# A change to a kernel

A Trainium2 kernel in Tile. Each change is traced through the code before it is run; then its result is given, and at the end why.

## The inputs

From the reference program:

~~~python
D_MODEL = 1024
BATCH = 1
SEQ = 512
DEPTH = 1
HG_HEADS = 8
HG_DK = 128
HG_DV = 128
HG_WIDTH = HG_HEADS * HG_DK
HG_VWIDTH = HG_HEADS * HG_DV
HG_CHUNK = 64
NSA_HEADS = 16
NSA_KV = 4
NSA_GROUP = NSA_HEADS // NSA_KV
NSA_DH = 64
NSA_WIDTH = NSA_HEADS * NSA_DH
NSA_KVW = NSA_KV * NSA_DH
CMP_LEN = 32
CMP_STRIDE = 16
CMP_HIDDEN = 256
SEL_BLOCK = 64
SEL_TOPK = 16
WINDOW = 512
Q_BLOCK = 64
ROPE_THETA = 500000.0
ROPE_DIM = NSA_DH // 4
D_FF = 4 * D_MODEL
PLE_DIM = 256
EPS = 1e-6
NEG = -1e30
IN_SIZES = [HG_WIDTH, HG_WIDTH, HG_VWIDTH, HG_VWIDTH,
            NSA_WIDTH, 6 * NSA_KVW, 3 * NSA_HEADS,
            D_MODEL, D_MODEL]
N_IN = int(sum(IN_SIZES))
SPLIT_POINTS = [int(v) for v in np.cumsum(IN_SIZES)[:-1]]
kernel_name = "hybrid_hgrn2_nsa_sandwich_block"
_drawn_inputs = setup_inputs
def setup_inputs(seed: int = 0) -> dict:
    key = jax.random.key(seed)
    k = jax.random.split(key, 24)
    f32 = jnp.float32
    nrm = lambda kk, shape, sc: jax.random.normal(kk, shape, f32) * sc
    gain = lambda kk, n: 1.0 + 0.05 * jax.random.normal(kk, (DEPTH, n), f32)
    return {
        "x": nrm(k[0], (BATCH, SEQ, D_MODEL), 1.0),
        "p": nrm(k[1], (DEPTH, BATCH, SEQ, PLE_DIM), 1.0),
        "w_in": nrm(k[2], (DEPTH, D_MODEL, N_IN), D_MODEL ** -0.5),
        "w_branch_a": nrm(k[3], (DEPTH, HG_VWIDTH, D_MODEL), HG_VWIDTH ** -0.5),
        "w_branch_b": nrm(k[4], (DEPTH, NSA_WIDTH, D_MODEL), NSA_WIDTH ** -0.5),
        "w_out": nrm(k[5], (DEPTH, D_MODEL, D_MODEL), D_MODEL ** -0.5),
        "norm_pre_mix": gain(k[6], D_MODEL),
        "norm_post_mix": gain(k[7], D_MODEL),
        "norm_pre_mlp": gain(k[8], D_MODEL),
        "norm_post_mlp": gain(k[9], D_MODEL),
        "hg_lb_logits": nrm(k[10], (DEPTH + 1, HG_WIDTH), 0.5),
        "hg_gnorm": gain(k[11], HG_DV),
        "cmp_pe_k": nrm(k[12], (DEPTH, CMP_LEN, NSA_DH), 0.1),
        "cmp_pe_v": nrm(k[13], (DEPTH, CMP_LEN, NSA_DH), 0.1),
        "cmp_wk1": nrm(k[14], (DEPTH, CMP_LEN * NSA_DH, CMP_HIDDEN), (CMP_LEN * NSA_DH) ** -0.5),
        "cmp_wk2": nrm(k[15], (DEPTH, CMP_HIDDEN, NSA_DH), CMP_HIDDEN ** -0.5),
        "cmp_wv1": nrm(k[16], (DEPTH, CMP_LEN * NSA_DH, CMP_HIDDEN), (CMP_LEN * NSA_DH) ** -0.5),
        "cmp_wv2": nrm(k[17], (DEPTH, CMP_HIDDEN, NSA_DH), CMP_HIDDEN ** -0.5),
        "w_up": nrm(k[18], (DEPTH, D_MODEL, D_FF), D_MODEL ** -0.5),
        "w_down": nrm(k[19], (DEPTH, D_FF, D_MODEL), D_FF ** -0.5),
        "w_ple": nrm(k[20], (DEPTH, PLE_DIM, D_MODEL), PLE_DIM ** -0.5),
        "w_ple_gate": nrm(k[21], (DEPTH, D_MODEL, D_MODEL), D_MODEL ** -0.5),
        "norm_ple": gain(k[22], D_MODEL),
    }
def setup_inputs(seed=0):
    import zlib
    import numpy as np
    out = dict(_drawn_inputs(seed))
    spreads = {}
    factors = {'cmp_pe_k': 8.0}
    for name, (base, spread) in spreads.items():
        noise = np.random.default_rng([zlib.crc32(name.encode()), seed]).standard_normal(out[name].shape)
        drawn = base * np.exp(spread * noise) if base else spread * noise
        out[name] = jnp.asarray(drawn.astype(out[name].dtype))
    for name, factor in factors.items():
        out[name] = (out[name] * factor).astype(out[name].dtype)
    return out
~~~

## The kernel

This version passes the check below.

~~~python
from contextlib import ExitStack
import concourse.bass as bass
import concourse.tile as tile
from concourse import mybir
from concourse._compat import with_exitstack
import concourse._compat as _compat
def _warn_once_fixed(msg, *args, **kwargs):
    pass
_compat.warn_once_per_call_stack = _warn_once_fixed
_compat.log.warn_once_per_call_stack = _warn_once_fixed
try:
    import concourse.bass as _b
    _b.log.warn_once_per_call_stack = _warn_once_fixed
except Exception:
    pass
FT = mybir.dt.float32
FR = mybir.dt.float32r
BF = mybir.dt.bfloat16
U8 = mybir.dt.uint8
AF = mybir.ActivationFunctionType
OP = mybir.AluOpType
AX = mybir.AxisListType
PSUM = bass.MemoryType.PSUM
DRAM = bass.MemoryType.DRAM
T = 512
D = 1024
NT = 4
NK = 8
EPS = 1e-6
HG = 8
LEVELS = [1, 2, 4, 8, 16, 32, 64]
C_KC, C_VC, C_KS, C_VS, C_KW, C_VW = (5120 + 256 * i for i in range(6))
C_NQ, C_GATE, C_GA, C_GB = 4096, 6656, 6704, 7728
@with_exitstack
def hybrid_layer(ctx: ExitStack, tc: tile.TileContext, x, p, w_in, w_branch_a, w_branch_b, w_out,
                 norm_pre_mix, norm_post_mix, norm_pre_mlp, norm_post_mlp, hg_lb_logits, hg_gnorm,
                 cmp_pe_k, cmp_pe_v, cmp_wk1, cmp_wk2, cmp_wv1, cmp_wv2, w_up, w_down, w_ple,
                 w_ple_gate, norm_ple, c_ident, c_rope, c_masks, c_causal, c_cmask, out):
    nc = tc.nc
    pe, act, dve, pool, sp = nc.tensor, nc.scalar, nc.vector, nc.gpsimd, nc.sync
    x, p, out = x[0], p[0, 0], out[0]
    w_in, w_branch_a, w_branch_b, w_out = w_in[0], w_branch_a[0], w_branch_b[0], w_out[0]
    w_up, w_down, w_ple, w_ple_gate = w_up[0], w_down[0], w_ple[0], w_ple_gate[0]
    cmp_pe, cmp_w1, cmp_w2 = ((cmp_pe_k[0], cmp_pe_v[0]), (cmp_wk1[0], cmp_wv1[0]),
                              (cmp_wk2[0], cmp_wv2[0]))
    const = ctx.enter_context(tc.tile_pool(name="const", bufs=1))
    wpool = [tc.alloc_tile_pool(name="wts", bufs=3, side="right")]
    scr = ctx.enter_context(tc.tile_pool(name="scr", bufs=1, space=DRAM))
    def row_bcast(ap, n):
        return bass.AP(tensor=ap.tensor, offset=ap.offset, ap=[[0, 128], [1, n]])
    def k_rows(w, r0, nk, c0, n):
        return w[r0:r0 + nk * 128, c0:c0 + n].rearrange("(k p) c -> p k c", p=128)
    ident = const.tile([128, 128], FT, name="ident")
    identr = const.tile([128, 128], FR, name="identr")
    identb = const.tile([128, 128], BF, name="identb")
    half = const.tile([128, 4], FT, name="half")
    dve.memset(half, -0.5)
    def split(hi, lo, src, lo_eng=None):
        act.copy(hi, src)
        (lo_eng or dve).tensor_sub(lo, src, hi)
    rec, marks = [], []
    def mark(m, w=1.0):
        marks.append((m.ins, w + (marks[-1][1] if marks else 0.0)))
    def spread(scale=1.0):
        n = len(rec)
        for i, ins in enumerate(rec):
            pos = i / n * scale * marks[-1][1] if marks else 0
            after = next((a for a, w in marks if w >= pos), None)
            if after is not None and i:
                tc.add_manual_dep(ins, after.name, mybir.DependencyInfo(
                    mybir.DependencyClass.NoSync, mybir.DependencyReason.DATA), reason="spread")
        rec.clear()
        marks.clear()
    def mm3(ps, lh, ll, rh, rl, first, last):
        rec.append(pe.matmul(ps, lh, rh, start=first, stop=False).ins)
        pe.matmul(ps, lh, rl, start=False, stop=False)
        pe.matmul(ps, ll, rh, start=False, stop=last)
    lo_eng = [dve]
    wcount = [0]
    def weights(parts, shape):
        a, b = shape
        wts = wpool[wcount[0] % len(wpool)]
        wcount[0] += 1
        raw = wts.tile([128, 1024], FT, name="raw", tag="raw", bufs=2 if wts is wpool[0] else 1)[:, :a * b].rearrange(
            "p (a b) -> p a b", a=a)
        for src, (p0, p1), (a0, a1), (c0, c1) in parts:
            sp.dma_start(raw[p0:p1, a0:a1, c0:c1], src)
        hi = wts.tile([128, 1024], FR, name="whi", tag="whi")[:, :a * b].rearrange(
            "p (a b) -> p a b", a=a)
        lo = wts.tile([128, 1024], FR, name="wlo", tag="wlo")[:, :a * b].rearrange(
            "p (a b) -> p a b", a=a)
        split(hi, lo, raw, lo_eng[0])
        return hi, lo
    def w_simple(w, r0, nk, c0, n):
        return weights([(k_rows(w, r0, nk, c0, n), (0, 128), (0, nk), (0, n))], (nk, n))
    def job_t(w, c0, mov, psp, m=128):
        hi, lo = w_simple(w, 0, NK, c0, m)
        ps = psp.tile([128, 512], FT, name="ps", tag="main")
        for k in range(NK):
            mm3(ps[:m], hi[:, k], lo[:, k], mov[0][:, k], mov[1][:, k], k == 0, k == NK - 1)
        return ps
    def job_n(chunks, stat, psp, evac):
        for t in range(NT):
            ps = psp.tile([128, 512], FT, name="ps", tag="main")
            for k in range(NK):
                hi, lo = chunks[k // 4]
                s = slice(t * 128, t * 128 + 128)
                pe_first, pe_last = k == 0, k == NK - 1
                o = ps[:, :256]
                rec.append(pe.matmul(o, stat[0][:, k, s], hi[:, k % 4], start=pe_first, stop=False).ins)
                pe.matmul(o, stat[0][:, k, s], lo[:, k % 4], start=False, stop=False)
                pe.matmul(o, stat[1][:, k, s], hi[:, k % 4], start=False, stop=pe_last)
            evac(t, ps[:, :256])
    def n_chunks(w, cols):
        res = []
        for r in range(2):
            parts, c = [], 0
            for c0, n in cols:
                parts.append((k_rows(w, r * 512, 4, c0, n), (0, 128), (0, 4), (c, c + n)))
                c += n
            res.append(weights(parts, (4, c)))
        return res
    def rstd(dst, ss, eps, pool_):
        m = pool_.tile(list(ss.shape), FT, name="ms", tag="ms")
        dve.tensor_scalar(m, ss, 1.0 / D, eps, op0=OP.mult, op1=OP.add)
        pool.tensor_tensor(dst, m, half[:, :ss.shape[1]], op=OP.pow)
    def transpose4(psp, srcs, tag="tr"):
        ps = psp.tile([128, 512], FT, name="tr", tag=tag)
        for i, s in enumerate(srcs):
            pe.transpose(ps[:, i * 128:(i + 1) * 128], s, ident)
        return ps
    ut_pool = tc.alloc_tile_pool(name="ut", reuse_waits="tile", bufs=1)
    uh = ut_pool.tile([128, NK, 512], FR, name="uh")
    ul = ut_pool.tile([128, NK, 512], FR, name="ul")
    mainp = tc.alloc_tile_pool(name="mainp", reuse_waits="tile", bufs=2, space=PSUM)
    with tc.tile_pool(name="pre", reuse_waits="tile", bufs=2) as pre, \
            tc.tile_pool(name="prep", reuse_waits="tile", bufs=2, space=PSUM) as prep:
        xs = [pre.tile([128, D], FT, name="xt", bufs=4) for _ in range(NT)]
        wn = pre.tile([8, 128], FT, name="wn", bufs=1)
        wcol = pre.tile([128, 8], FT, name="wcol", bufs=1)
        sp.dma_start(xs[0], x[0:128])
        sp.dma_start(ident, c_ident)
        sp.dma_start(wn, norm_pre_mix[0].rearrange("(k c) -> k c", c=128))
        first_chunks = n_chunks(w_in, [(C_KS, 128), (C_VS, 128)])
        for t in range(1, NT):
            sp.dma_start(xs[t], x[t * 128:(t + 1) * 128])
        act.copy(identr, ident)
        dve.tensor_copy(identb, ident)
        pw_ = prep.tile([128, 512], FT, name="tr", tag="tr")
        pe.transpose(pw_[:, :8], wn, ident[:8, :8])
        dve.tensor_copy(wcol, pw_[:, :8])
        for t in range(NT):
            sq = pre.tile([128, D], FT, name="sq")
            ss = pre.tile([128, 1], FT, name="ss")
            rs = pre.tile([128, 1], FT, name="rs")
            act.activation(sq, xs[t], AF.Square, accum_out=ss)
            rstd(rs, ss, EPS, pre)
            un = pre.tile([128, D], FT, name="un")
            dve.tensor_scalar(un, xs[t], rs, None, op0=OP.mult)
            for g in range(2):
                ps = transpose4(prep, [un[:, (4 * g + i) * 128:(4 * g + i + 1) * 128] for i in range(4)])
                for i in range(4):
                    k = 4 * g + i
                    src, s = ps[:, i * 128:i * 128 + 128], slice(t * 128, t * 128 + 128)
                    act.activation(uh[:, k, s], src, AF.Copy, scale=wcol[:, k:k + 1])
                    dve.scalar_tensor_tensor(ul[:, k, s], src, wcol[:, k:k + 1], uh[:, k, s].bitcast(FT),
                                             op0=OP.mult, op1=OP.subtract)
    gA_d = scr.tile([8, 128, 512], FT, name="gA_d")
    gB_d = scr.tile([8, 128, 512], FT, name="gB_d")
    yh_d = scr.tile([128, 8, 512], FT, name="yh_d")
    yl_d = scr.tile([128, 8, 512], FT, name="yl_d")
    def gate_tanh(c0, dst, pl, m0, m1):
        for m in range(m0, m1):
            pb = job_t(w_in, c0 + m * 128, (uh, ul), mainp)
            tg = pl.tile([128, 512], FT, name="gt", tag="gt")
            act.activation(tg, pb, AF.Tanh, scale=0.5)
            act.dma_start(dst[m], tg)
    ns_keep = tc.alloc_tile_pool(name="nsk", reuse_waits="tile", bufs=1, side="right")
    bd = ns_keep.tile([128, 4, 64], FT, name="bd")
    pool.memset(bd, 0.0)
    vch = ns_keep.tile([128, 4, 128], FR, name="vch")
    gate = ns_keep.tile([128, NT, 48], FT, name="gate")
    cmask = ns_keep.tile([128, NT, 32], FT, name="cmask")
    sp.dma_start(cmask, c_cmask.rearrange("(t p) n -> p t n", p=128))
    valid = ns_keep.tile([128, NT], FT, name="valid")
    dve.memset(valid, 1.0)
    dve.tensor_scalar(valid[:, 0:1], cmask[:, 0, 0:1], 0.0, None, op0=OP.is_equal)
    rope = ns_keep.tile([128, NT, 32], FT, name="rope")
    sp.dma_start(rope, c_rope.rearrange("(t p) n -> p t n", p=128))
    causal = ns_keep.tile([128, 128], BF, name="causal")
    cf = ns_keep.tile([128, 128], FT, name="cf")
    sp.dma_start(cf, c_causal)
    dve.tensor_copy(causal, cf)
    cp = tc.alloc_tile_pool(name="cp", reuse_waits="tile", bufs=1)
    prp = tc.alloc_tile_pool(name="prp", reuse_waits="tile", bufs=2, space=PSUM)
    def main_ps():
        return mainp.tile([128, 512], FT, name="ps", tag="main")
    def cmp_ps():
        return prp.tile([128, 512], FT, name="cps", tag="cp")
    pets = []
    for b in range(2):
        pet = cp.tile([128, 16], FT, name=f"pet{b}")
        pen = cp.tile([16, 128], FT, name="pen")
        sp.dma_start(pen, cmp_pe[b].rearrange("(j two) d -> j (two d)", two=2))
        pp = cmp_ps()
        pe.transpose(pp[:, :16], pen, ident[:16, :16])
        act.copy(pet, pp[:, :16])
        pets.append(pet)
    def cmp_load(b):
        kcd = [cp.tile([128, 512], FT, name=f"kcd{g}", bufs=2) for g in range(4)]
        for gp in range(2):
            ps = job_t(w_in, (C_KC, C_VC)[b] + gp * 128, (uh, ul), mainp)
            for j in range(2):
                src = ps[j * 64:j * 64 + 64]
                act.copy(kcd[2 * gp + j][0:64], src)
                dve.tensor_copy(kcd[2 * gp + j][64:128, 0:511], src[:, 1:512])
        return kcd
    def cmp_core(b, kcd):
        pet = pets[b]
        ph = cmp_ps()
        for a in range(2):
            xh = cp.tile([128, 8, 4, 32], FR, name="xh", bufs=2)
            xl = cp.tile([128, 8, 4, 32], FR, name="xl", bufs=2)
            for g in range(4):
                xf = cp.tile([128, 8, 32], FT, name="xf", bufs=2)
                pool.memset(xf[:, :, 31:32], 0.0)
                kv = kcd[g].rearrange("p (n j two) -> p j n two", j=8, two=2)
                dve.tensor_add(xf[:, :, 0:31], kv[:, :, a:a + 31, 0],
                               pet[:, 8 * a:8 * a + 8, None].to_broadcast([128, 8, 31]))
                split(xh[:, :, g], xl[:, :, g], xf)
            for c in range(2):
                hi, lo = w_simple(cmp_w1[b], (2 * a + c) * 512, 4, 0, 256)
                for k in range(4):
                    J = 4 * c + k
                    mm3(ph[:, :256], xh[:, J].rearrange("p g n -> p (g n)"),
                        xl[:, J].rearrange("p g n -> p (g n)"), hi[:, k], lo[:, k],
                        a == 0 and J == 0, a == 1 and J == 7)
        return ph
    def cmp_out(b, ph):
        hx = cp.tile([128, 256], FT, name="hx")
        act.copy(hx, ph[:, :256])
        ht = cp.tile([128, 256], FT, name="ht")
        act.activation(ht, hx, AF.Square)
        dve.tensor_scalar(ht, ht, 0.044715, 1.0, op0=OP.mult, op1=OP.add)
        dve.tensor_mul(ht, ht, hx)
        act.activation(ht, ht, AF.Tanh, scale=0.7978845608028654)
        dve.scalar_tensor_tensor(ht, ht, 1.0, hx, op0=OP.add, op1=OP.mult)
        pt = cmp_ps()
        for i in range(2):
            pe.transpose(pt[:, i * 128:i * 128 + 128], ht[:, i * 128:i * 128 + 128], ident)
        hT = cp.tile([128, 2, 128], FT, name="hT")
        act.copy(hT, pt[:, :256].rearrange("p (a b) -> p a b", a=2))
        w2 = cp.tile([128, 2, 128], FT, name="w2")
        for i in range(2):
            sp.dma_start(w2[:, :, i * 64:i * 64 + 64],
                         cmp_w2[b].rearrange("(k p) c -> p k c", p=128))
        po = cmp_ps()
        if b == 0:
            for i in range(2):
                pe.matmul(po[:, :128], w2[:, i], hT[:, i], start=(i == 0), stop=(i == 1))
            pov = po[:, :128].rearrange("p (g n) -> p g n", g=4)
            for j in range(2):
                act.activation(bd[j * 64:j * 64 + 64, :, j * 32:j * 32 + 32],
                               pov[j * 64:j * 64 + 64], AF.Copy, scale=0.5)
        else:
            for g in range(4):
                for i in range(2):
                    pe.matmul(po[:32, g * 64:g * 64 + 64], hT[:, i, g * 32:g * 32 + 32],
                              w2[:, i, 0:64], start=(i == 0), stop=(i == 1))
            vc = cp.tile([32, 4, 64], FT, name="vc")
            act.activation(vc, po[:32, :256].rearrange("p (g d) -> p g d", g=4), AF.Copy, scale=0.5)
            for r in range(0, 128, 32):
                act.copy(vch[r:r + 32, :, 0:64], vc)
                dve.tensor_sub(vch[r:r + 32, :, 64:128], vc, vch[0:32, :, 0:64])
    def gate_job():
        pg = job_t(w_in, C_GATE, (uh, ul), mainp, m=48)
        gt = cp.tile([48, 512], FT, name="gt")
        act.activation(gt, pg[:48], AF.Tanh, scale=0.5)
        pp = cmp_ps()
        for t in range(NT):
            pe.transpose(pp[:, t * 48:t * 48 + 48], gt[:, t * 128:t * 128 + 128], ident[:48, :48])
        dve.tensor_scalar(gate, pp[:, :192].rearrange("p (t n) -> p t n", t=4), 1.0, None, op0=OP.add)
        dve.tensor_mul(gate[:, :, 0:16], gate[:, :, 0:16],
                       valid[:, :, None].to_broadcast([128, 4, 16]))
    ns = tc.alloc_tile_pool(name="ns", reuse_waits="tile", bufs=2, side="right")
    def rope_apply(xn, t, H):
        c = rope[:, t, None, 0:16].to_broadcast([128, H, 16])
        s1 = rope[:, t, None, 16:24].to_broadcast([128, H, 8])
        s2 = rope[:, t, None, 24:32].to_broadcast([128, H, 8])
        a = ns.tile([128, H, 16], FT, name="ra", tag=f"ra{H}")
        b = ns.tile([128, H, 16], FT, name="rb", tag=f"rb{H}")
        pool.tensor_mul(a, xn[:, :, 0:16], c)
        pool.tensor_mul(b[:, :, 0:8], xn[:, :, 8:16], s1)
        pool.tensor_mul(b[:, :, 8:16], xn[:, :, 0:8], s2)
        pool.tensor_add(a, a, b)
        return a
    trp = [prp, "tr"]
    def tr_r(srcs):
        ps = trp[0].tile([128, 512], FR, name="trr", tag=trp[1])
        for i, s in enumerate(srcs):
            pe.transpose(ps[:, i * 128:(i + 1) * 128], s, identr)
        return ps
    def kv_job(pr, ck, cv, kdst, vdst, chunks=None):
        KH, KL, V = [], [], vdst
        st = ns.tile([128, 2, NT, 2, 128], FR, name="stage", bufs=1)
        hn, ln = st[:, 0], st[:, 1]
        def evac(t, ps):
            kn = ns.tile([128, 2, 64], FT, name="knat")
            act.copy(kn, ps[:, 0:128].rearrange("p (g d) -> p g d", g=2))
            ra = rope_apply(kn, t, 2)
            dve.tensor_copy(kn[:, :, 0:16], ra)
            k2 = kn[:, :, None, :].to_broadcast([128, 2, 2, 64])
            h2 = hn[:, t].rearrange("p g (a d) -> p g a d", a=2)
            act.copy(h2, k2)
            dve.tensor_sub(ln[:, t].rearrange("p g (a d) -> p g a d", a=2), k2, h2)
            for j in range(2):
                s = ps[:, 128 + j * 64:192 + j * 64]
                split(V[j][:, t, 0:64], V[j][:, t, 64:128], s)
        job_n(chunks or n_chunks(w_in, [(ck + pr * 128, 128), (cv + pr * 128, 128)]),
              (uh, ul), mainp, evac)
        for j in range(2):
            for src, dst, e in ((hn, KH, 0), (ln, KL, 1)):
                ps = tr_r([src[:, t, j] for t in range(NT)])
                kt = kdst[2 * j + e]
                if e:
                    act.copy(kt, ps.bitcast(FT))
                else:
                    dve.tensor_copy(kt, ps)
                dst.append(kt)
        return KH, KL, V
    def q_job(g):
        return q_rest(*q_main(g))
    def q_main(g):
        qsn = ns.tile([128, NT, 4, 128], FR, name="stage", bufs=1)
        qn = ns.tile([128, NT, 256], FT, name="qn", bufs=1)
        def evac(t, ps):
            act.activation(qn[:, t], ps, AF.Copy, scale=0.125)
            q4 = qn[:, t].rearrange("p (h d) -> p h d", h=4)
            ra = rope_apply(q4, t, 4)
            act.copy(qsn[:, t, :, 0:16], ra)
            act.copy(qsn[:, t, :, 16:64], q4[:, :, 16:64])
            dve.tensor_sub(qsn[:, t, :, 64:80], ra, qsn[:, t, :, 0:16])
            dve.tensor_sub(qsn[:, t, :, 80:128], q4[:, :, 16:64], qsn[:, t, :, 16:64])
        job_n(n_chunks(w_in, [(C_NQ + g * 256, 256)]), (uh, ul), mainp, evac)
        return qsn, qn
    def q_rest(qsn, qn):
        qs = [ns.tile([128, 512], FR, name="qs", tag="qs", bufs=8) for _ in range(4)]
        for h in range(4):
            ps = tr_r([qsn[:, t, h] for t in range(NT)])
            if h % 2:
                act.copy(qs[h], ps.bitcast(FT))
            else:
                dve.tensor_copy(qs[h], ps)
        qt = []
        for i in range(2):
            ps = trp[0].tile([128, 512], FT, name="trq", tag=trp[1])
            for t in range(NT):
                pe.transpose(ps[:, t * 128:t * 128 + 128], qn[:, t, i * 128:i * 128 + 128], ident)
            qq = ns.tile([128, 512], FT, name="qt", bufs=2)
            act.copy(qq, ps)
            qt.append(qq)
        return qs, qt
    def cmp_soft(g, qt):
        pc = trp[0].tile([128, 512], FT, name="pc", tag=trp[1])
        for t in range(NT):
            for i in range(2):
                o = t * 128 + i * 64
                pe.matmul(pc[:, o:o + 64], qt[i][:, t * 128:t * 128 + 128], bd[:, g],
                          start=True, stop=True)
        sc = ns.tile([128, NT, 4, 32], FT, name="sc")
        dve.tensor_add(sc, pc.rearrange("p (t h n) -> p t h n", t=4, h=4),
                       cmask[:, :, None, :].to_broadcast([128, NT, 4, 32]))
        s3 = sc.rearrange("p t h n -> p (t h) n")
        mx = ns.tile([128, 16], FT, name="cmx")
        dve.tensor_reduce(mx, s3, axis=AX.X, op=OP.max)
        dve.tensor_sub(s3, s3, mx[:, :, None].to_broadcast([128, 16, 32]))
        act.activation(s3, s3, AF.Exp)
        sm = ns.tile([128, 16], FT, name="csm")
        dve.tensor_reduce(sm, s3, axis=AX.X, op=OP.add)
        rc = ns.tile([128, 16], FT, name="crc")
        dve.reciprocal(rc, sm)
        dve.tensor_mul(rc.rearrange("p (t h) -> p t h", t=4), rc.rearrange("p (t h) -> p t h", t=4),
                       gate[:, :, 4 * g:4 * g + 4])
        pool.tensor_mul(s3, s3, rc[:, :, None].to_broadcast([128, 16, 32]))
        return sc
    def cmp_probs(sc):
        chl = []
        for t in range(NT):
            pct = trp[0].tile([128, 512], FT, name="pct", tag=trp[1])
            for h in range(4):
                pe.transpose(pct[:32, h * 128:h * 128 + 128], sc[:, t, h], ident)
            if t % 2 == 0:
                chl.append(ns.tile([128, 512], FR, name="chl", bufs=4))
            o, c = t % 2 * 64, chl[-1]
            act.copy(c[o:o + 32], pct[:32])
            dve.tensor_sub(c[o + 32:o + 64], pct[:32], c[o:o + 32])
        return chl
    def attend(g, qs, chl, kvs):
        P2, j = divmod(g, 2)
        def scores(t, br):
            KH, KL, V = kvs[br]
            q, nk = slice(t * 128, t * 128 + 128), (t + 1) * 128
            Ps, sums = [], at.tile([128, 4], FT, name="sums", bufs=4)
            for h in range(4):
                ps = nsp.tile([128, 512], FT, name="ps_s", tag="sc")
                pe.matmul(ps[:, :nk], qs[h][:, q], KH[j][:, :nk], start=True, stop=False)
                pe.matmul(ps[:, :nk], qs[h][:, q], KL[j][:, :nk], start=False, stop=False)
                mark(pe.matmul(ps[:, nk - 128:nk], identb, causal, start=False, stop=True), nk / 512)
                nm = at.tile([128, 1], FT, name="nm", bufs=6)
                dve.tensor_reduce(nm, ps[:, :nk], axis=AX.X, op=OP.max, negate=True)
                pt = at.tile([128, 512], FT, name="P", bufs=8)
                act.activation(pt[:, :nk], ps[:, :nk], AF.Exp, bias=nm, accum_out=sums[:, h:h + 1])
                Ps.append(pt)
            r = at.tile([128, 4], FT, name="r", bufs=4)
            dve.reciprocal(r, sums)
            gi = 16 * (br + 1) + 4 * g
            dve.tensor_mul(r, r, gate[:, t, gi:gi + 4])
            for h in range(4):
                if h < 3:
                    dve.tensor_scalar(Ps[h][:, :nk], Ps[h][:, :nk], r[:, h:h + 1], None, op0=OP.mult)
                else:
                    act.activation(Ps[h][:, :nk], Ps[h][:, :nk], AF.Copy, scale=r[:, h:h + 1])
            return Ps
        def values(t, br, Ps, py):
            V = kvs[br][2]
            for kt in range(t + 1):
                ps = transpose4(nsp, [Ps[h][:, kt * 128:kt * 128 + 128] for h in range(4)])
                hi = at.tile([128, 512], FR, name="pth")
                lo = at.tile([128, 512], FR, name="ptl")
                split(hi, lo, ps)
                pe.matmul(py, V[j][:, kt], hi, start=(br == 0 and kt == 0), stop=False)
                mark(pe.matmul(py, V[j][:, kt], lo, start=False, stop=False), 1.0)
        def store(t, py):
            q = slice(t * 128, t * 128 + 128)
            a, b = slice(j * 64, j * 64 + 64), slice(64 - j * 64, 128 - j * 64)
            tmp = at.tile([128, 512], FT, name="ytmp", bufs=1)
            act.activation(tmp[a], py[b], AF.Copy, scale=0.5)
            dve.scalar_tensor_tensor(tmp[a], py[a], 0.5, tmp[a], op0=OP.mult, op1=OP.add)
            yh = at.tile([128, 512], FR, name="yh", bufs=1)
            yl = at.tile([128, 512], FR, name="yl", bufs=1)
            act.copy(yh[a], tmp[a])
            pool.tensor_sub(yl[a], tmp[a], yh[a])
            for e, d, o in ((act, yh_d, yh), (pool, yl_d, yl)):
                e.dma_start(d[a, 4 * P2:4 * P2 + 4, q],
                            o.bitcast(FT)[a].rearrange("p (h t) -> p h t", h=4))
        steps = [(t, br) for t in range(NT) for br in range(2)]
        pend = scores(*steps[0])
        yield True
        for i, (t, br) in enumerate(steps):
            nxt = scores(*steps[i + 1]) if i + 1 < len(steps) else None
            if br == 0:
                py = nsp.tile([128, 512], FT, name="py", tag="py")
            values(t, br, pend, py)
            pend = nxt
            if br:
                o = t % 2 * 64
                pe.matmul(py, vch[o:o + 64, g], chl[t // 2][o:o + 64], start=False, stop=True)
                store(t, py)
            yield True
    def together(*gens):
        live = list(gens)
        while live:
            live = [g for g in live if next(g, None) is not None]
    def ks_tiles():
        return [[ns.tile([128, 512], FR, name="kt", bufs=8) for _ in range(4)] for _ in range(2)]
    def kv_tiles(pl):
        return ([[pl.tile([128, 512], FR, name="kt", bufs=8) for _ in range(4)] for _ in range(2)],
                [[pl.tile([128, 4, 128], FR, name="V", bufs=4) for _ in range(2)] for _ in range(2)])
    kv_dst = [kv_tiles(ns)]
    def kv(pr, br, chunks=None):
        return kv_job(pr, (C_KS, C_KW)[br], (C_VS, C_VW)[br], kv_dst[pr][0][br], kv_dst[pr][1][br], chunks)
    gp = tc.alloc_tile_pool(name="gp", reuse_waits="tile", bufs=2)
    k0 = kv(0, 0, first_chunks)
    kcd = cmp_load(0)
    vcd = cmp_load(1)
    k1 = kv(0, 1)
    ph = cmp_core(0, kcd)
    gate_job()
    q0, qt0 = q_job(0)
    cmp_out(0, ph)
    ph = cmp_core(1, vcd)
    gate_tanh(C_GB, gB_d, gp, 0, 1)
    sc0 = cmp_soft(0, qt0)
    q1, qt1 = q_job(1)
    gate_tanh(C_GB, gB_d, gp, 1, 2)
    cmp_out(1, ph)
    c0 = cmp_probs(sc0)
    sc1 = cmp_soft(1, qt1)
    gate_tanh(C_GB, gB_d, gp, 2, 3)
    c1 = cmp_probs(sc1)
    gate_tanh(C_GB, gB_d, gp, 3, 4)
    gp.release()
    cp.release()
    prp.release()
    kv2 = tc.alloc_tile_pool(name="kv2", reuse_waits="tile", bufs=1)
    kv_dst.append(kv_tiles(kv2))
    trp[:] = [mainp, "main"]
    nsp = tc.alloc_tile_pool(name="nsp", reuse_waits="tile", bufs=2, space=PSUM)
    at = gp = tc.alloc_tile_pool(name="at", reuse_waits="tile", bufs=2, side="right")
    lo_eng[0] = pool
    rec.clear()
    def advance(a, na, b=None, nb=0):
        for i in range(max(na, nb)):
            if i < na:
                next(a, None)
            if i < nb:
                next(b, None)
    a0 = attend(0, q0, c0, (k0, k1))
    advance(a0, 6)
    kb = kv(1, 0)
    gate_tanh(C_GB, gB_d, gp, 4, 5)
    spread(1)
    a1 = attend(1, q1, c1, (k0, k1))
    advance(a0, 4, a1, 6)
    kb = kb, kv(1, 1)
    gate_tanh(C_GB, gB_d, gp, 5, 6)
    q2 = q_main(2)
    spread(1)
    q2, qt2 = q_rest(*q2)
    c2 = cmp_probs(cmp_soft(2, qt2))
    a2 = attend(2, q2, c2, kb)
    advance(a1, 4, a2, 6)
    gate_tanh(C_GB, gB_d, gp, 6, 7)
    gate_tanh(C_GB, gB_d, gp, 7, 8)
    q3 = q_main(3)
    spread(1)
    q3, qt3 = q_rest(*q3)
    c3 = cmp_probs(cmp_soft(3, qt3))
    a3 = attend(3, q3, c3, kb)
    advance(a2, 4, a3, 6)
    gate_tanh(C_GA, gA_d, gp, 0, 1)
    gate_tanh(C_GA, gA_d, gp, 1, 2)
    spread(1)
    advance(a3, 4)
    gate_tanh(C_GA, gA_d, gp, 2, 3)
    gate_tanh(C_GA, gA_d, gp, 3, 4)
    spread(1)
    lo_eng[0] = dve
    kv2.release()
    at.release()
    nsp.release()
    ns.release()
    ns_keep.release()
    yt_pool = tc.alloc_tile_pool(name="yt", reuse_waits="tile", bufs=1, side="right")
    yah = yt_pool.tile([128, 8, 512], FR, name="yah")
    yal = yt_pool.tile([128, 8, 512], FR, name="yal")
    hg = tc.alloc_tile_pool(name="hg", reuse_waits="tile", bufs=2)
    hgp = tc.alloc_tile_pool(name="hgp", reuse_waits="tile", bufs=3, space=PSUM)
    lbl = hg.tile([16, 128], FT, name="lbl", bufs=1)
    sp.dma_start(lbl, hg_lb_logits.rearrange("l (h c) -> (l h) c", c=128))
    lbp = hgp.tile([128, 512], FT, name="lbp", tag="misc")
    pe.transpose(lbp[:, :16], lbl, ident[:16, :16])
    lbt = hg.tile([128, 16], FT, name="lbt", bufs=1)
    dve.tensor_copy(lbt, lbp[:, :16])
    lbd = hg.tile([128, 8], FT, name="lbd", bufs=1)
    dve.tensor_sub(lbd, lbt[:, 0:8], lbt[:, 8:16])
    act.activation(lbd, lbd, AF.Tanh, scale=0.5)
    lba = hg.tile([128, 8], FT, name="lba", bufs=1)
    lbb = hg.tile([128, 8], FT, name="lbb", bufs=1)
    lbn = hg.tile([128, 8], FT, name="lbn", bufs=1)
    dve.tensor_scalar(lba, lbd, -0.25, 0.25, op0=OP.mult, op1=OP.add)
    dve.tensor_scalar(lbb, lbd, 0.25, 0.75, op0=OP.mult, op1=OP.add)
    dve.tensor_scalar(lbn, lba, -1.0, None, op0=OP.mult)
    masks = hg.tile([128, 448], U8, name="masks", bufs=1)
    maskf = wpool[0].tile([128, 1024], FT, name="raw", tag="raw", bufs=2)[:, :448]
    sp.dma_start(maskf, c_masks)
    dve.tensor_copy(masks, maskf)
    gnr = hg.tile([128, 128], FT, name="gnr", bufs=1)
    sp.dma_start(gnr, row_bcast(hg_gnorm, 128))
    dve.tensor_scalar(gnr, gnr, 0.5, None, op0=OP.mult)
    ATs = []
    for i in range(2):
        at = hg.tile([128, 4, 128], FT, name=f"at{i}", bufs=1)
        pool.memset(at, 0.0)
        ATs.append(at)
    def hgrn_main(pr):
        v = hg.tile([128, NT, 256], FT, name="v")
        job_n(n_chunks(w_in, [(2048 + pr * 256, 256)]), (uh, ul), mainp,
              lambda t, ps: act.copy(v[:, t], ps))
        g2 = hg.tile([128, NT, 256], FT, name="g2")
        def evac_g(t, ps):
            tg = hg.tile([128, 256], FT, name="tg")
            act.activation(tg, ps, AF.Tanh, scale=0.5)
            dve.scalar_tensor_tensor(tg, tg, 1.0, ps, op0=OP.add, op1=OP.mult)
            pool.tensor_mul(g2[:, t].rearrange("p (j c) -> p j c", j=2),
                            tg.rearrange("p (j c) -> p j c", j=2),
                            gnr[:, None, :].to_broadcast([128, 2, 128]))
        job_n(n_chunks(w_in, [(3072 + pr * 256, 256)]), (uh, ul), mainp, evac_g)
        heads = []
        for j in range(2):
            h = 2 * pr + j
            pf = job_t(w_in, 1024 + h * 128, (uh, ul), mainp)
            th = hg.tile([128, 512], FT, name="th")
            act.activation(th, pf, AF.Tanh, scale=0.5)
            f = hg.tile([128, 512], FT, name="f", bufs=4)
            dve.tensor_scalar(f, th, lba[:, h:h + 1], lbb[:, h:h + 1], op0=OP.mult, op1=OP.add)
            ks = hg.tile([128, 512], FT, name="ks", bufs=4)
            dve.tensor_scalar(ks, th, lbn[:, h:h + 1], lba[:, h:h + 1], op0=OP.mult, op1=OP.add)
            pq = job_t(w_in, h * 128, (uh, ul), mainp)
            tq = hg.tile([128, 512], FT, name="tq")
            act.activation(tq, pq, AF.Tanh, scale=0.5)
            q0 = hg.tile([128, 512], FT, name="q0", bufs=4)
            dve.scalar_tensor_tensor(q0, tq, 1.0, pq, op0=OP.add, op1=OP.mult)
            qp = hg.tile([128, 512], FT, name="qp", bufs=4)
            pool.tensor_mul(qp, q0, f)
            heads.append((f, ks, q0, qp))
        return heads, v, g2
    def hgrn_head(h, f, ks, q0, qp, v, g2):
        j = h % 2
        at = ATs[j]
        def second(ap, b):
            return ap.rearrange("p (n two b) -> p n two b", two=2, b=b)[:, :, 1, :]
        def level(l):
            b = LEVELS[l]
            ps = hgp.tile([128, 4, 64], FT, name="lev", tag="lev", bufs=3)
            for c in range(4):
                s = slice(c * 128, c * 128 + 128)
                pe.matmul(ps[:, c].rearrange("p (n b) -> p n b", b=b), ks[:, s], second(qp[:, s], b),
                          start=True, stop=True)
            return ps
        def place(l, ps):
            b = LEVELS[l]
            if b >= 32:
                for s0 in range(0, 128, 2 * b):
                    act.copy(at[s0:s0 + b, :, s0 + b:s0 + 2 * b],
                             ps[s0:s0 + b, :, s0 // 2:s0 // 2 + b])
                return
            dst = at.rearrange("p c (n two b) -> p c n two b", two=2, b=b)[:, :, :, 1, :]
            m = masks[:, 128 + 64 * l:192 + 64 * l].rearrange("p (n b) -> p n b", b=b)
            dve.copy_predicated(dst, m[:, None].to_broadcast([128, 4, 64 // b, b]),
                                ps.rearrange("p c (n b) -> p c n b", b=b))
        pd = hgp.tile([128, 4, 128], FT, name="lev0", tag="lev", bufs=3)
        for c in range(4):
            pe.matmul(pd[:, c], ks[:, c * 128:c * 128 + 128], q0[:, c * 128:c * 128 + 128],
                      start=True, stop=True)
        dve.copy_predicated(at, masks[:, None, 0:128].to_broadcast([128, 4, 128]), pd)
        p0 = None
        tot = f
        for l, b in enumerate(LEVELS):
            p1 = level(l)
            nb = 512 // (2 * b)
            tv = tot.rearrange("p (n two) -> p n two", two=2)
            qv = qp.rearrange("p (n two b) -> p n two b", two=2, b=b)[:, :, 1, :]
            kv = ks.rearrange("p (n two b) -> p n two b", two=2, b=b)[:, :, 0, :]
            dve.tensor_mul(qv, qv, tv[:, :, 0:1].to_broadcast([128, nb, b]))
            pool.tensor_mul(kv, kv, tv[:, :, 1:2].to_broadcast([128, nb, b]))
            nt_ = hg.tile([128, nb], FT, name=f"tot{b}")
            dve.tensor_mul(nt_, tv[:, :, 0], tv[:, :, 1])
            tot = nt_
            if l:
                place(l - 1, p0)
            p0 = p1
            yield True
        place(len(LEVELS) - 1, p0)
        pk = hgp.tile([128, 512], FT, name="pk", tag="misc")
        for c in range(3):
            pe.transpose(pk[:, c * 128:c * 128 + 128], ks[:, c * 128:c * 128 + 128], ident)
        yield True
        kn = hg.tile([128, 384], FT, name="kn")
        act.copy(kn, pk[:, :384])
        vj = v[:, :, j * 128:(j + 1) * 128]
        pu = hgp.tile([128, 512], FT, name="pu", tag="misc")
        for c in range(3):
            pe.matmul(pu[:, c * 128:c * 128 + 128], kn[:, c * 128:c * 128 + 128], vj[:, c],
                      start=True, stop=True)
        yield True
        S = hg.tile([128, 3, 128], FT, name="S")
        act.copy(S[:, 0], pu[:, 0:128])
        for c in range(1, 3):
            dve.scalar_tensor_tensor(S[:, c], S[:, c - 1], tot[:, c:c + 1],
                                     pu[:, c * 128:c * 128 + 128], op0=OP.mult, op1=OP.add)
        po = hgp.tile([128, 512], FT, name="po", tag="misc")
        for c in range(4):
            s = slice(c * 128, c * 128 + 128)
            pe.matmul(po[:, s], at[:, c], vj[:, c], start=True, stop=(c == 0))
            if c:
                pe.matmul(po[:, s], qp[:, s], S[:, c - 1], start=False, stop=True)
        yield True
        sq = hg.tile([128, 512], FT, name="hsq")
        act.activation(sq, po, AF.Square)
        ss = hg.tile([128, 4], FT, name="ss")
        dve.tensor_reduce(ss, sq.rearrange("p (c d) -> p c d", c=4), axis=AX.X, op=OP.add)
        ms = hg.tile([128, 4], FT, name="hms")
        dve.tensor_scalar(ms, ss, 1.0 / 128, EPS * 512.0, op0=OP.mult, op1=OP.add)
        rs = hg.tile([128, 4], FT, name="hrs")
        pool.tensor_tensor(rs, ms, half, op=OP.pow)
        yield True
        gr = hg.tile([128, 4, 128], FT, name="gr")
        pool.tensor_mul(gr, g2[:, :, j * 128:(j + 1) * 128],
                        rs[:, :, None].to_broadcast([128, 4, 128]))
        y = hg.tile([128, 4, 128], FT, name="y")
        dve.tensor_mul(y, po.rearrange("p (c d) -> p c d", c=4), gr)
        yield True
        py = transpose4(hgp, [y[:, c] for c in range(4)], tag="misc")
        split(yah[:, h], yal[:, h], py)
    for pr in range(4):
        heads, v, g2 = hgrn_main(pr)
        live = [hgrn_head(2 * pr + j, *heads[j], v, g2) for j in range(2)]
        while live:
            live = [g for g in live if next(g, None) is not None]
    gate_tanh(C_GA, gA_d, hg, 4, 8)
    hgp.release()
    hg.release()
    ut_pool.release()
    yb_pool = ctx.enter_context(tc.tile_pool(name="yb", reuse_waits="tile", bufs=1))
    hpool = ctx.enter_context(tc.tile_pool(name="hp", reuse_waits="tile", bufs=1))
    h1 = hpool.tile([128, NT, D], FT, name="h1")
    facc = hpool.tile([128, NT, D], FT, name="facc")
    wpool.append(tc.alloc_tile_pool(name="wtx", reuse_waits="tile", bufs=3))
    mg = tc.alloc_tile_pool(name="mg", reuse_waits="tile", bufs=1)
    mgh = mg.tile([128, 8, 512], FR, name="mgh")
    mgl = mg.tile([128, 8, 512], FR, name="mgl")
    ybh = yb_pool.tile([128, 8, 512], FR, name="ybh", tag="yh")
    ybl = yb_pool.tile([128, 8, 512], FR, name="ybl", tag="yl")
    for k in range(8):
        sp.dma_start(ybh[:, k].bitcast(FT), yh_d[:, k])
        sp.dma_start(ybl[:, k].bitcast(FT), yl_d[:, k])
    wb = w_branch_b.rearrange("(a j k p) c -> j p a k c", a=2, j=2, p=64)
    with tc.tile_pool(name="mm", reuse_waits="tile", bufs=2, side="right") as mm:
        for m in range(8):
            ta = mm.tile([128, 512], FT, name="ta")
            pool.dma_start(ta, gA_d[m])
            tb = mm.tile([128, 512], FT, name="tb")
            pool.dma_start(tb, gB_d[m])
            hi, lo = weights([(wb[j, :, a, :, m * 128:(m + 1) * 128], (j * 64, j * 64 + 64),
                               (4 * a, 4 * a + 4), (0, 128)) for j in range(2) for a in range(2)],
                             (8, 128))
            pb = mainp.tile([128, 512], FT, name="ps", tag="main")
            for k in range(NK):
                mm3(pb, hi[:, k], lo[:, k], ybh[:, k], ybl[:, k], k == 0, k == NK - 1)
            dve.scalar_tensor_tensor(tb, tb, 1.0, pb, op0=OP.add, op1=OP.mult)
            pa = job_t(w_branch_a, m * 128, (yah, yal), mainp)
            dve.scalar_tensor_tensor(ta, ta, 1.0, pa, op0=OP.add, op1=OP.mult)
            dve.tensor_add(tb, tb, ta)
            split(mgh[:, m], mgl[:, m], tb)
    mainp.release()
    yt_pool.release()
    tp = ctx.enter_context(tc.tile_pool(name="tp", reuse_waits="tile", bufs=2, space=PSUM))
    vh = yb_pool.tile([128, NK, 512], FR, name="vh", tag="yh")
    vl = yb_pool.tile([128, NK, 512], FR, name="vl", tag="yl")
    def row(pool_, w, name):
        r = pool_.tile([128, D], FT, name=name, bufs=1)
        pool.dma_start(r, row_bcast(w, D))
        return r
    def to_t(src, t, hi, lo):
        for g in range(2):
            ps = transpose4(tp, [src[:, (4 * g + i) * 128:(4 * g + i + 1) * 128] for i in range(4)])
            s = (slice(None), slice(4 * g, 4 * g + 4), slice(t * 128, t * 128 + 128))
            split(hi[s], lo[s], ps.rearrange("p (k t) -> p k t", k=4))
    def proj_n(w, stat, nk, evac):
        for c in range(2):
            ch = [w_simple(w, kk * 128, 2, c * 512, 512) for kk in range(0, nk, 2)]
            for t in range(NT):
                ps = tp.tile([128, 512], FT, name="acc", tag="acc", bufs=3)
                s = slice(t * 128, t * 128 + 128)
                for k in range(nk):
                    hi, lo = ch[k // 2]
                    pe.matmul(ps, stat[0][:, k, s], hi[:, k % 2], start=(k == 0), stop=False)
                    pe.matmul(ps, stat[0][:, k, s], lo[:, k % 2], start=False, stop=False)
                    pe.matmul(ps, stat[1][:, k, s], hi[:, k % 2], start=False, stop=(k == nk - 1))
                evac(c, t, ps)
    def halves(ap):
        return [ap[:, 0:512], ap[:, 512:1024]]
    def sumsq(pl, src, dst):
        sq = pl.tile([128, 512], FT, name="sqs", bufs=1)
        act.activation(sq, src, AF.Square, accum_out=dst)
    def rms(pl, ss, eps):
        a = pl.tile([128, 1], FT, name="rsa")
        b = pl.tile([128, 1], FT, name="rsb")
        r = pl.tile([128, 1], FT, name="rsr")
        dve.tensor_scalar(a, ss[:, 0:1], 1.0 / D, eps, op0=OP.mult, op1=OP.add)
        dve.scalar_tensor_tensor(b, ss[:, 1:2], 1.0 / D, a, op0=OP.mult, op1=OP.add)
        pool.tensor_tensor(r, b, half[:, 0:1], op=OP.pow)
        return r
    def residual(pl, zws, ss, eps, base, dst):
        r = rms(pl, ss, eps)
        for z, b, d in zip(zws, halves(base), halves(dst)):
            dve.scalar_tensor_tensor(d, z, r, b, op0=OP.mult, op1=OP.add)
    with tc.tile_pool(name="wo", reuse_waits="tile", bufs=2, side="right") as wo:
        w_post = row(wo, norm_post_mix, "w_post")
        w_pre = row(wo, norm_pre_mlp, "w_pre")
        sss = [wo.tile([128, 2], FT, name="ssz", bufs=4) for _ in range(NT)]
        def evac_o(c, t, ps):
            sumsq(wo, ps, sss[t][:, c:c + 1])
            zw = halves(facc[:, t])[c]
            dve.tensor_mul(zw, ps, halves(w_post)[c])
            if c == 0:
                return
            xt = wo.tile([128, D], FT, name="xt")
            pool.dma_start(xt, x[t * 128:(t + 1) * 128])
            residual(wo, halves(facc[:, t]), sss[t], 4 * EPS, xt, h1[:, t])
            s2 = wo.tile([128, 2], FT, name="ssh")
            for i, hh in enumerate(halves(h1[:, t])):
                sumsq(wo, hh, s2[:, i:i + 1])
            r = rms(wo, s2, EPS)
            vn = wo.tile([128, D], FT, name="vn")
            for hh, w, d in zip(halves(h1[:, t]), halves(w_pre), halves(vn)):
                dve.scalar_tensor_tensor(d, hh, r, w, op0=OP.mult, op1=OP.mult)
            to_t(vn, t, vh, vl)
        proj_n(w_out, (mgh, mgl), NK, evac_o)
    mg.release()
    pn = wpool[0].tile([128, 1024], FT, name="raw", tag="raw", bufs=2).rearrange(
        "p (t c) -> p t c", t=NT)
    sp.dma_start(pn, p.rearrange("(t q) c -> q t c", q=128))
    pq = tc.alloc_tile_pool(name="pq", reuse_waits="tile", bufs=1)
    pth = pq.tile([128, 2, 512], FR, name="pth")
    ptl = pq.tile([128, 2, 512], FR, name="ptl")
    for i in range(2):
        ps = transpose4(tp, [pn[:, t, i * 128:(i + 1) * 128] for t in range(NT)])
        split(pth[:, i], ptl[:, i], ps)
    with tc.tile_pool(name="ff", reuse_waits="tile", bufs=2, side="right") as ff:
        fhl = [[ff.tile([128, NK, 512], FR, name=f"f{e}{i}", bufs=1) for e in "hl"] for i in range(2)]
        ssf = [pq.tile([128, 2], FT, name=f"ssf{t}") for t in range(NT)]
        def up_mm(ps, wt, n0, n1):
            for k in range(NK):
                mm3(ps[:, n0:n1], wt[0][:, k], wt[1][:, k], vh[:, k, n0:n1], vl[:, k, n0:n1],
                    k == 0, k == NK - 1)
        for qd in range(4):
            fh, fl = fhl[qd % 2]
            def up_evac(m, ps):
                r = ff.tile([128, 512], FT, name="r")
                act.activation(r, ps, AF.Relu)
                act.activation(r, r, AF.Square)
                split(fh[:, m], fl[:, m], r)
            early = 4 if qd == 0 else 0
            held = []
            for m in range(early):
                wt = w_simple(w_up, 0, NK, (qd * 8 + m) * 128, 128)
                ps = tp.tile([128, 512], FT, name="up", tag="up", bufs=3)
                up_mm(ps, wt, 0, 256)
                held.append((wt, ps))
                if len(held) == 3:
                    w_, p_ = held.pop(0)
                    up_mm(p_, w_, 256, 512)
                    up_evac(m - 2, p_)
            for i, (wt, ps) in enumerate(held):
                up_mm(ps, wt, 256, 512)
                up_evac(early - len(held) + i, ps)
            for m in range(early, 8):
                wt = w_simple(w_up, 0, NK, (qd * 8 + m) * 128, 128)
                ps = tp.tile([128, 512], FT, name="up", tag="up", bufs=3)
                up_mm(ps, wt, 0, 512)
                up_evac(m, ps)
            def evac_d(c, t, ps, qd=qd):
                d = facc[:, t, c * 512:c * 512 + 512]
                if qd == 0:
                    act.copy(d, ps)
                else:
                    dve.tensor_add(d, ps, d)
                if qd == 3:
                    sumsq(ff, d, ssf[t][:, c:c + 1])
                    dve.tensor_mul(d, d, halves(w_post2)[c])
            if qd < 3:
                proj_n(w_down[qd * 1024:(qd + 1) * 1024], (fh, fl), NK, evac_d)
        w_post2 = row(pq, norm_post_mlp, "w_post2")
        def evac_d3(c, t, ps):
            evac_d(c, t, ps)
            if c == 1:
                residual(ff, halves(facc[:, t]), ssf[t], EPS, h1[:, t], h1[:, t])
                to_t(h1[:, t], t, vh2, vl2)
        vh2 = yb_pool.tile([128, NK, 512], FR, name="vh2", tag="yh")
        vl2 = yb_pool.tile([128, NK, 512], FR, name="vl2", tag="yl")
        proj_n(w_down[3072:4096], (fh, fl), NK, evac_d3)
    with tc.tile_pool(name="pl", reuse_waits="tile", bufs=2, side="right") as pl:
        pw = pl.tile([128, NT, D], FT, name="pw", bufs=1)
        w_pl = row(pl, norm_ple, "w_pl")
        proj_n(w_ple, (pth, ptl), 2,
               lambda c, t, ps: act.copy(pw[:, t, c * 512:c * 512 + 512], ps))
        sse = [pl.tile([128, 2], FT, name="sse", bufs=4) for _ in range(NT)]
        def evac_e(c, t, ps):
            tg = pl.tile([128, 512], FT, name="tg")
            act.activation(tg, ps, AF.Tanh, scale=0.5)
            d = pw[:, t, c * 512:c * 512 + 512]
            dve.scalar_tensor_tensor(d, tg, 1.0, d, op0=OP.add, op1=OP.mult)
            sumsq(pl, d, sse[t][:, c:c + 1])
            dve.tensor_mul(d, d, halves(w_pl)[c])
            if c == 1:
                o = pl.tile([128, D], FT, name="o")
                residual(pl, halves(pw[:, t]), sse[t], 4 * EPS, h1[:, t], o)
                for i in range(2):
                    sp.dma_start(out[t * 128:(t + 1) * 128, i * 512:i * 512 + 512],
                                 o[:, i * 512:i * 512 + 512])
        proj_n(w_ple_gate, (vh2, vl2), NK, evac_e)
    pq.release()
    wpool[1].release()
    wpool[0].release()
_INS = ['x', 'p', 'w_in', 'w_branch_a', 'w_branch_b', 'w_out', 'norm_pre_mix', 'norm_post_mix',
        'norm_pre_mlp', 'norm_post_mlp', 'hg_lb_logits', 'hg_gnorm', 'cmp_pe_k', 'cmp_pe_v',
        'cmp_wk1', 'cmp_wk2', 'cmp_wv1', 'cmp_wv2', 'w_up', 'w_down', 'w_ple', 'w_ple_gate',
        'norm_ple']
def _constants():
    import numpy as np
    ident = np.eye(128, dtype=np.float32)
    inv = np.asarray(500000.0 ** (-np.arange(8) * 2.0 / 16), np.float32)
    ang = np.arange(T, dtype=np.float32)[:, None] * inv[None, :]
    c, s = np.cos(ang), np.sin(ang)
    rope = np.concatenate([c, c, -s, s], axis=1).astype(np.float32)
    i = np.arange(128)
    masks = [i[:, None] == i[None, :]]
    for b in LEVELS[:5]:
        t = i[i // b % 2 == 1]
        masks.append((i[:, None] // (2 * b) == t[None, :] // (2 * b)) & (i[:, None] // b % 2 == 0))
    masks = np.concatenate(masks, axis=1).astype(np.float32)
    causal = np.where(i[None, :] <= i[:, None], 0.0, -1e30).astype(np.float32)
    n = np.arange(32)
    cmask = np.where((n[None, :] * 16 + 31 <= np.arange(T)[:, None]) & (n[None, :] < 31),
                     0.0, -1e30).astype(np.float32)
    cmask[:, 31] = -2e30
    return {'c_ident': ident, 'c_rope': rope, 'c_masks': masks, 'c_causal': causal, 'c_cmask': cmask}
def kernel(**inputs):
    import numpy as _np
    import concourse.bacc as _bacc
    import concourse.tile as _tile
    from concourse import mybir as _mybir
    from concourse.bass_utils import run_bass_kernel_spmd as _run
    nc = _bacc.Bacc("TRN2", target_bir_lowering=False, num_devices=1)
    arrays, args = {}, []
    for name, a in [(n, inputs[n]) for n in _INS] + list(_constants().items()):
        a = _np.ascontiguousarray(a)
        arrays[f"in_{name}_dram"] = a
        args.append(nc.dram_tensor(f"in_{name}_dram", a.shape, _mybir.dt.from_np(a.dtype), kind="ExternalInput").ap())
    args.append(nc.dram_tensor("out_0_dram", (1, T, D), _mybir.dt.float32, kind="ExternalOutput").ap())
    with _tile.TileContext(nc, schedule_with_timeline_sim=True) as tc:
        hybrid_layer(tc, *args)
    r = _run(nc, [arrays], core_ids=[0])
    return r.results[0]["out_0_dram"]
~~~

## The check

Each version is built for the chip and then run in the instruction-level simulator with its race detector on. The run must end, and the outputs must be finite and agree with the reference within bounds. A version can fail by a data race, a semaphore race, a deadlock, NaN or inf, wrong values, a read of memory that it has not written, or a refusal by the build. The simulator fills memory that was never written with NaN and refuses most reads of bytes that still belong to an earlier tile. Tile gives a tile its slot at its first write; tiles of one tag take their slots in the order in which the code first writes them, while other ready work may be reordered; a deadlock over slots is found when the kernel is built.

## Change 1, to the kernel above

~~~diff
--- before.py
+++ after.py
@@ -481,14 +481,10 @@
     ph = cmp_core(1, vcd)
     gate_tanh(C_GB, gB_d, gp, 0, 1)
     sc0 = cmp_soft(0, qt0)
-    q1, qt1 = q_job(1)
     gate_tanh(C_GB, gB_d, gp, 1, 2)
     cmp_out(1, ph)
     c0 = cmp_probs(sc0)
-    sc1 = cmp_soft(1, qt1)
     gate_tanh(C_GB, gB_d, gp, 2, 3)
-    c1 = cmp_probs(sc1)
-    gate_tanh(C_GB, gB_d, gp, 3, 4)
     gp.release()
     cp.release()
     prp.release()
@@ -507,33 +503,36 @@
                 next(b, None)
     a0 = attend(0, q0, c0, (k0, k1))
     advance(a0, 6)
+    q1 = q_main(1)
     kb = kv(1, 0)
-    gate_tanh(C_GB, gB_d, gp, 4, 5)
+    gate_tanh(C_GB, gB_d, gp, 3, 4)
     spread(1)
+    q1, qt1 = q_rest(*q1)
+    c1 = cmp_probs(cmp_soft(1, qt1))
     a1 = attend(1, q1, c1, (k0, k1))
     advance(a0, 4, a1, 6)
     kb = kb, kv(1, 1)
-    gate_tanh(C_GB, gB_d, gp, 5, 6)
+    gate_tanh(C_GB, gB_d, gp, 4, 5)
     q2 = q_main(2)
     spread(1)
     q2, qt2 = q_rest(*q2)
     c2 = cmp_probs(cmp_soft(2, qt2))
     a2 = attend(2, q2, c2, kb)
     advance(a1, 4, a2, 6)
+    gate_tanh(C_GB, gB_d, gp, 5, 6)
     gate_tanh(C_GB, gB_d, gp, 6, 7)
-    gate_tanh(C_GB, gB_d, gp, 7, 8)
     q3 = q_main(3)
     spread(1)
     q3, qt3 = q_rest(*q3)
     c3 = cmp_probs(cmp_soft(3, qt3))
     a3 = attend(3, q3, c3, kb)
     advance(a2, 4, a3, 6)
+    gate_tanh(C_GB, gB_d, gp, 7, 8)
     gate_tanh(C_GA, gA_d, gp, 0, 1)
-    gate_tanh(C_GA, gA_d, gp, 1, 2)
     spread(1)
     advance(a3, 4)
+    gate_tanh(C_GA, gA_d, gp, 1, 2)
     gate_tanh(C_GA, gA_d, gp, 2, 3)
-    gate_tanh(C_GA, gA_d, gp, 3, 4)
     spread(1)
     lo_eng[0] = dve
     kv2.release()
@@ -698,7 +697,7 @@
         live = [hgrn_head(2 * pr + j, *heads[j], v, g2) for j in range(2)]
         while live:
             live = [g for g in live if next(g, None) is not None]
-    gate_tanh(C_GA, gA_d, hg, 4, 8)
+    gate_tanh(C_GA, gA_d, hg, 3, 8)
     hgp.release()
     hg.release()
     ut_pool.release()
~~~

### Trace

1. The diff, in order.
 - The early phase loses `q_job(1)`, `cmp_soft(1, qt1)`, `cmp_probs(sc1)` and the `gate_tanh` for C_GB 3.
 - After `advance(a0, 6)`, `q_main(1)` comes before `kv(1, 0)`. `gate_tanh` C_GB 3 and `spread(1)` follow, then `q_rest(*q1)` and `c1 = cmp_probs(cmp_soft(1, qt1))`. Tags touched include `stage`, `qn`, `qs`, `qt`, `sc`, `chl` in `ns`, and `main` in PSUM.
 - The remaining gate jobs each shift by one.
 - The last gate call becomes `hg, 3, 8`.

2. Gate coverage. C_GB is written for 0, 1, 2 early, then 3, 4, 5, 6, 7: eight slices of `gB_d`. C_GA is written for 0, then 1, 2, then 3 to 7: eight slices of `gA_d`. Every `gA_d[m]` and `gB_d[m]` read in the `mm` loop has a writer.

3. Names and inputs of the moved work. `q1` is first the pair (qsn, qn), then is rebound with `qt1`, both before `attend(1, ...)`. `bd` is filled by `cmp_out(0, ph)`, and `gate` and `cmask` live in `ns_keep`; all precede `cmp_soft(1, qt1)`. `vch` is filled by `cmp_out(1, ph)`, still early. `uh` and `ul` live until `ut_pool.release()`. None of these is missing.

4. PSUM of the moved work. `trp[:] = [mainp, "main"]` is now in force, so `tr_r`, `trq`, `pc` and `pct` of group 1 take `main` slots. `mainp` has bufs=2, shared with `job_n` and `job_t`. Each tile is [128, 512] of 4 bytes, or 2048 bytes, one bank. No shape grows and no bank is added.

5. Rings for group 1. `qs` has 8 slots: q0 takes four and q1 four, and q2 then waits for group 0, whose `advance(a0, 4, ...)` precedes it. `chl` has 4 slots with two per group, so c0 and c1 fit. `qt` has 2, and qt0's last reader is `cmp_soft(0, qt0)`. These close.

6. The `stage` ring. `q_main` has `qsn = ns.tile([128, NT, 4, 128], FR, name="stage", bufs=1)` and `kv_job` has `st = ns.tile([128, 2, NT, 2, 128], FR, name="stage", bufs=1)`. Each is 2048 elements, or 8192 bytes, per partition, with the same pool and name and one slot. Does any stage tile now live across the next one's first write? New order: `q_main(1)` writes qsn; `kv(1, 0)` writes st; `q_rest(*q1)` reads qsn in `tr_r([qsn[:, t, h] for t in range(NT)])`. The reader comes after the next tile's writer. For groups 2 and 3 no `kv` stands between main and rest, so only group 1 has this shape.

7. Could the scheduler hoist the group 1 transposes ahead of the write to st? Each needs a `main` tile, and tiles of one tag are first written in code order. Ahead of them in `main` are `kv(1, 0)`'s four `job_n` tiles, its four `tr_r` tiles and one `gate_tanh` tile.
 - t=0: `act.copy(kn, ...)` fills knat slot 0 and the splits fill V, so ps 0 can go. `act.copy(h2, k2)` is st's first write and waits for qsn's release.
 - t=1: knat slot 1 is filled and ps 1 goes. The `ln` and `hn` writes wait.
 - t=2: kn needs knat slot 0, but its readers are the blocked `h2` copy and `ln` subtraction. The copy out of ps 2 cannot run, so ps 2 stays.
 - t=3: kn comes after t=2's in the tag, so ps 3 stays too. Both `main` slots are held.

8. Correction of scope: the knat jam is not even needed. `kv_job`'s first `tr_r` reads `hn[:, t, j]`, which is st, so its first write to `main` depends on st being written. The `qs` transposes take `main` tiles after it. The cycle is: st write waits for qsn release; qsn release waits for the `q_rest` transposes; these wait for their `main` tiles; those follow kv's `trr` tiles; and these need st.

9. Do `spread(1)` edges or engine choice alter this? They only add NoSync edges from recorded matmuls to attention marks and remove no ordering. `a0` still has two steps left after its six, but they lie later in the code and free no stage slot.

10. Weighing. The data coverage, ring counts for `qs`, `chl` and `qt`, and the gate ranges hold. The single `stage` slot together with the ordered `main` tag forms a closed cycle on every schedule, so no timing escapes it. The forecast is that slot allocation stops with a deadlock while the kernel is built, before any value is computed.

Verdict before the run: it deadlocks (chance of passing: 4 in 100).

### Result

The version deadlocked.

~~~text
DeadlockException: Deadlock detected!
Tile stage_2072 (needed by I-2121, InstTensorCopy from kernel.py::314) is waiting for a slot of tag 'stage' (without tag= or offset=, a tile's tag is its name) of pool 'ns' (bufs=1); all of that tag's slots are held by stage_1914.
Tile knat_2192 (needed by I-2193, InstTensorCopy from kernel.py::309) is waiting for a slot of tag 'knat' (without tag= or offset=, a tile's tag is its name) of pool 'ns' (bufs=2); all of that tag's slots are held by knat_2112, knat_2152.
Tile raw_3223 (needed by I-3224, InstDMACopy from kernel.py::87) is waiting for a slot of tag 'raw' (without tag= or offset=, a tile's tag is its name) of pool 'wts' (bufs=2); all of that tag's slots are held by raw_3181, raw_3217.
Tile whi_3183 (needed by I-3185, InstTensorCopy from kernel.py::59) is waiting for a slot of tag 'whi' (without tag= or offset=, a tile's tag is its name) of pool 'wts' (bufs=3); all of that tag's slots are held by whi_2273, whi_2986, whi_2993.
If the tiles on a line above must be live at the same time, raise bufs= for their tag or give some of them another tag.
  line 922, in kernel: with _tile.TileContext(nc, schedule_with_timeline_sim=True) as tc:
~~~

## Trying a fix

Steps 6 to 8 found it: `stage_2072`, the `st` of `kv(1, 0)`, waits for group 1's `stage_1914`, which `q_rest` still reads; `knat_2192`, behind 2112 and 2152, is step 7's jam. The `raw` and `whi` waits are likely downstream. `q_main(1)` must follow `kv(1, 0)`.

~~~diff
--- before.py
+++ after.py
@@ -504,7 +504,7 @@
     a0 = attend(0, q0, c0, (k0, k1))
     advance(a0, 6)
-    q1 = q_main(1)
     kb = kv(1, 0)
     gate_tanh(C_GB, gB_d, gp, 3, 4)
+    q1 = q_main(1)
     spread(1)
     q1, qt1 = q_rest(*q1)
~~~

`kv(1, 0)` now finishes its `trr` transposes before `qsn` takes the one `stage` slot, and no `kv` stands between `q_main(1)` and `q_rest`. This is the order that groups 2 and 3 already use. No tile or pool grows. The remaining risk is a fault the deadlock hid while `a0` is paused, but `qs` holds 4 + 4 of 8, `chl` 2 + 2 of 4, and `qt` 2 of 2 after `qt0` is read. Chance of passing: 93 in 100.

The patched version passed the check.

The run confirms that the new order closes the cycle and that no second fault stood behind it in the check; the patched version was not run on a chip. The patch cures the fault. That `q_main(1)` "must follow" `kv(1, 0)` is too strict: by the slot rule, `q_rest` placed before `kv(1, 0)` would also break this cycle, and so would a second `stage` slot if it fits. The patch also moves `q_main(1)` behind the gate job, which the `stage` slot does not ask for, since `gate_tanh` writes no `stage` tile. It keeps the later start of group 1, and gives up only having `kv(1, 0)` and a gate job between `q_main(1)` and `q_rest`. No other printed place has a `kv` between the halves.

## Why change 1 failed

The rule that decides is that tiles of one tag take their slots in the order of first writes in the code. With one `stage` slot, the last reader of `qsn` must therefore not depend on anything that needs the next `stage` tile. The rule comes from the stated slot ordering, and the message shows the slot held. The kernel before the change kept to it by calling `q_job(1)` whole, with no `kv` between its halves.

On a chip. The build stops while the instructions are being ordered, so no program exists and nothing reaches a chip.

The trace in hindsight. Steps 6 to 8 decided it, and the run bears out the closed wait that they traced. The stall that step 7 placed at t=2 shows in the message as well.

Step 9 is false where it says "`a0` still has two steps left after its six". `attend` yields once before its loop and once in each of 8 trips, so six advances finish five trips and three remain. The finding does not rest on it.

The gate ranges recount correctly, eight slices each. The pass of the patched version agrees with the ring counts of step 5.

To carry over. When a job is split into a main half and a rest half, check every tag that stays live between the halves, and whether work put between them first writes that same tag with too few slots. Then check whether the late reader depends on that work, for example because a tile that it writes, here in PSUM, queues behind that work's tiles.
